# A change to a kernel

A Trainium2 kernel in Tile for eight cores. Each change is traced through the code before it is run; then its result is given, and at the end why.

## The inputs

From the reference program:

~~~python
D_MODEL = 1024
BATCH = 1
SEQ = 512
DEPTH = 1
NSA_HEADS = 16
NSA_KV_GROUPS = 4
NSA_Q_PER_GROUP = NSA_HEADS // NSA_KV_GROUPS
NSA_HEAD_DIM = 64
CMP_BLOCK = 32
CMP_STRIDE = 16
CMP_HIDDEN = 4 * NSA_HEAD_DIM
SEL_BLOCK = 64
SEL_TOPK = 8
WINDOW = 512
Q_BLOCK = 64
SSM_D_INNER = 2 * D_MODEL
SSM_HEAD_DIM = 64
SSM_HEADS = SSM_D_INNER // SSM_HEAD_DIM
SSM_GROUPS = 4
SSM_STATE = 128
SSM_CONV = 4
SSM_CHUNK = 128
FFN_HIDDEN = 2816
FFN_CONV = 3
Q_W = NSA_HEADS * NSA_HEAD_DIM
KV_W = NSA_KV_GROUPS * NSA_HEAD_DIM
NSA_GATE_W = 3 * NSA_HEADS
SSM_BC_W = SSM_GROUPS * SSM_STATE
SSM_XBC_W = SSM_D_INNER + 2 * SSM_BC_W
IN_SIZES = (Q_W, KV_W, KV_W, KV_W, KV_W, KV_W, KV_W, NSA_GATE_W, SSM_D_INNER, SSM_XBC_W, SSM_HEADS, D_MODEL, D_MODEL)
IN_W = Q_W + 6 * KV_W + NSA_GATE_W + SSM_D_INNER + SSM_XBC_W + SSM_HEADS + 2 * D_MODEL
EPS = 1e-6
NEG_INF = -1e30
kernel_name = 'hybrid_nsa_ssd_convglu_block'
~~~

The reference program's inputs, by name, type and shape, before any split over the cores:

~~~text
x: bfloat16 [1, 512, 1024]
norm1_w: bfloat16 [1, 1024]
w_in: bfloat16 [1, 1024, 9808]
nsa_q_gain: bfloat16 [1, 64]
nsa_k_gain: bfloat16 [1, 3, 64]
cmp_pe_k: bfloat16 [1, 32, 64]
cmp_pe_v: bfloat16 [1, 32, 64]
cmp_wk1: bfloat16 [1, 2048, 256]
cmp_wk2: bfloat16 [1, 256, 64]
cmp_wv1: bfloat16 [1, 2048, 256]
cmp_wv2: bfloat16 [1, 256, 64]
ssm_conv_w: bfloat16 [1, 4, 3072]
ssm_conv_b: bfloat16 [1, 3072]
ssm_dt_bias: bfloat16 [1, 32]
ssm_a_log: bfloat16 [1, 32]
ssm_d: bfloat16 [1, 32]
ssm_norm_w: bfloat16 [1, 2048]
w_proj_a: bfloat16 [1, 1024, 1024]
w_proj_b: bfloat16 [1, 2048, 1024]
w_out: bfloat16 [1, 1024, 1024]
norm2_w: bfloat16 [1, 1024]
ffn_w_up: bfloat16 [1, 1024, 5632]
ffn_conv_w: bfloat16 [1, 3, 5632]
ffn_conv_b: bfloat16 [1, 5632]
ffn_w_down: bfloat16 [1, 2816, 1024]
~~~

## The kernel

This version passes the check below.

~~~python
import numpy as np
import ml_dtypes
import concourse.bass as bass
from concourse import mybir
from concourse.kernels.custom_comms.mesh import tile_mesh_allgather_device, tile_mesh_alltoall_device
BF = mybir.dt.bfloat16
F32 = mybir.dt.float32
AF = mybir.ActivationFunctionType
ALU = mybir.AluOpType
AX = mybir.AxisListType
NEG = -1e30
EPS = 1e-6
def input_shard_spec():
    return {}
def _consts():
    bf = ml_dtypes.bfloat16
    i = np.arange(128)
    ident = np.eye(128)
    m1 = np.where(i[None, :] > i[:, None], NEG, 0.0)
    tgt = (i[:, None] > i[None, :]).astype(float)
    tle = (i[:, None] <= i[None, :]).astype(float)
    ones = np.ones((128, 128))
    bd = (i[:, None] // 64 == i[None, :] // 64).astype(float)
    c = np.arange(32)
    t = np.arange(512)
    cend = 16 * c + 31
    vis = (t[:, None] >= cend[None, :]) & (c[None, :] < 31)
    cm1 = np.where(vis, 0.0, NEG).reshape(4, 128, 32).transpose(1, 0, 2).reshape(128, 128)
    big = np.concatenate([ident, m1, tgt, tle, ones, bd, cm1], axis=1).astype(bf)
    cm2 = np.where(vis, 0.0, NEG).T.astype(bf)
    kaug = np.zeros((32, 512 + 512 + 32))
    for r in range(3):
        kaug[r, 0:512] = t - 256
        kaug[r, 512:1024] = t - 256
        kaug[r, 1024:1056] = cend - 256
    kaug[3, 0:512] = 1.0
    kaug[4, 512:1024] = 1.0
    kaug[5, 1024:1056] = 1.0
    slq = np.zeros((8, 32, 2, 512), dtype=np.float32)
    sla = np.zeros((8, 2, 32), dtype=np.float32)
    for p in range(8):
        for h in range(2):
            s = np.float32(2.0 ** (-8.0 * (2 * p + h + 1) / 16))
            rem = float(s)
            for r in range(3):
                v = float(np.float32(rem).astype(bf))
                rem -= v
                slq[p, r, h, :] = v
                sla[p, h, r] = v
    return big, cm2, kaug.astype(bf), slq.astype(bf), sla.reshape(8, 64).astype(bf)
def kernel(tc, ins, outs):
    from contextlib import ExitStack
    nc = tc.nc
    G8 = [list(range(8))]
    sy = nc.sync
    V, A, PE, PL = nc.vector, nc.scalar, nc.tensor, nc.gpsimd
    SET_LN = "natural_log_exp_and_others"
    bigc, cm2c, kaugc, slqc, slac = _consts()
    bigd = nc.inline_tensor(bigc, name="c_big")
    cm2d = nc.inline_tensor(cm2c, name="c_cm2")
    kaugd = nc.inline_tensor(kaugc, name="c_kaug")
    slqd = nc.inline_tensor(slqc, name="c_slq")
    slad = nc.inline_tensor(slac, name="c_sla")
    w_in = ins["w_in"][0]
    gates, opener = {}, {}
    def link(d, o):
        tc.add_manual_dep(d.ins, o.ins.name, mybir.DependencyInfo(mybir.DependencyClass.Sync, mybir.DependencyReason.DATA))
    def gated(key, out, in_):
        d = sy.dma_start(out=out, in_=in_)
        if key in opener:
            link(d, opener[key])
        gates.setdefault(key, []).append(d)
    def open_gate(key, inst):
        opener[key] = inst
        for d in gates.get(key, ()):
            link(d, inst)
    g_kc, g_b, g_a = "kc", "b", "a"
    def a2a(dst, src):
        tile_mesh_alltoall_device(tc, dst, src, "R p S f -> S p R f", replica_groups=G8)
    def ag(dst, src):
        tile_mesh_allgather_device(tc, dst, src, "R p f -> S p R f", replica_groups=G8)
    with ExitStack() as st:
        kp = tc.keep_in_program_order
        def pre_table(name):
            kp(A.preload_act_table_set(name))
        sb = st.enter_context(tc.tile_pool(name="sb", bufs=1, side="left"))
        e1, e2 = ExitStack(), ExitStack()
        pe1 = e1.enter_context(tc.tile_pool(name="e1", bufs=1, side="left", reuse_waits="tile"))
        pe2 = e2.enter_context(tc.tile_pool(name="e2", bufs=1, side="right", reuse_waits="tile"))
        wk = e2.enter_context(tc.tile_pool(name="wk", bufs=2, side="right", reuse_waits="tile"))
        psA = st.enter_context(tc.tile_pool(name="psA", bufs=6, space=bass.MemoryType.PSUM))
        psB = st.enter_context(tc.tile_pool(name="psB", bufs=2, space=bass.MemoryType.PSUM))
        def T(shape, dt, name):
            return sb.tile(shape, dt, name=name)
        def T1(shape, dt, name):
            return pe1.tile(shape, dt, name=name)
        def T2(shape, dt, name):
            return pe2.tile(shape, dt, name=name)
        def bank(pool=psA, tag="bk"):
            return pool.tile([128, 512], F32, name="bk", tag=tag)
        xt = T1([128, 4, 1024], BF, "xt")
        xs_ap = ins["x"][0].rearrange("(t p) d -> p t d", p=128)
        cb = T([128, 7 * 128], BF, "cb")
        A.dma_start(out=cb[:, 0:128], in_=bigd[:, 0:128])
        for t in range(4):
            (sy if t % 2 else A).dma_start(out=xt[:, t, :], in_=xs_ap[:, t, :])
        ident, m1, tgt, tle, ones, bd, cm1 = [cb[:, 128 * i:128 * i + 128] for i in range(7)]
        PM = T([8, 128], BF, "PM")
        PQ = T([2, 128], BF, "PQ")
        PP = T([16, 128], BF, "PP")
        R = {"n1w": 0, "kg": 8, "qg": 9, "pe": 10}
        PC = T([5, 512], BF, "PC")
        sy.dma_start(out=PM[0:8, :], in_=ins["norm1_w"][0].rearrange("(k p) -> k p", p=128))
        psp = sy.partition_id()
        par = psp & 1
        grp2 = psp & 6
        def wload(name, segs, eng=sy):
            n = sum(s[1] for s in segs)
            w = T1([128, 8, n], BF, name)
            o = 0
            for off, c in segs:
                eng.dma_start(out=w[:, :, o:o + c],
                              in_=w_in[:, bass.ds(off, c)].rearrange("(k p) c -> p k c", p=128))
                o += c
            return w
        A.dma_start(out=cb[:, 128:896], in_=bigd[:, 128:896])
        wkk = wload("wkk", [(grp2 * 32 + 1536, 64), (grp2 * 32 + 2048, 64)])
        wq = wload("wq", [(psp * 128, 128)])
        sy.dma_start(out=PQ[0:1, :], in_=ins["nsa_k_gain"][0:1, 1:3, :].rearrange("a b d -> a (b d)"))
        for h in range(2):
            sy.dma_start(out=PQ[1:2, 64 * h:64 * h + 64], in_=ins["nsa_q_gain"][0:1, :])
        KT = [T2([96, 512], BF, "KTs"), T2([96, 512], BF, "KTw"), T2([96, 32], BF, "KTc")]
        QT1 = T2([96, 2, 512], BF, "QT1")
        QT2 = T2([96, 2, 512], BF, "QT2")
        sy.dma_start(out=QT1[64:96, :, :], in_=slqd[bass.ds(psp, 1), :, :, :].rearrange("a r h q -> r (a h) q"))
        slab = T([128, 2, 32], BF, "slab")
        sy.dma_start(out=slab[:].rearrange("p a b -> p (a b)"), in_=slad[bass.ds(psp, 1), :].broadcast_to([128, 64]))
        wv = wload("wv", [(grp2 * 32 + 1792, 64), (grp2 * 32 + 2304, 64), (psp * 6 + 2560, 6), (psp * 4 + 7728, 4)])
        dtb = T([128, 12], BF, "dtb")
        for i, nm in enumerate(("ssm_dt_bias", "ssm_a_log", "ssm_d")):
            sy.dma_start(out=dtb[:, 4 * i:4 * i + 4], in_=ins[nm][0:1, bass.ds(psp * 4, 4)].broadcast_to([128, 4]))
        wxs = wload("wxs", [(psp * 256 + 4656, 256)])
        cwv, cbv = ins["ssm_conv_w"][0], ins["ssm_conv_b"]
        for src, r, n in ((cwv, 0, 4), (cbv, 4, 1)):
            sy.dma_start(out=PC[r:r + n, 0:256], in_=src[:, bass.ds(psp * 256, 256)])
            sy.dma_start(out=PC[r:r + n, 256:512].rearrange("r (a c) -> r a c", a=2),
                         in_=src[:, 2048:3072].rearrange("r (a c) -> r a c", a=2)[:, :, bass.ds(grp2 * 64, 128)])
        wkc = wload("wkc", [(par * 256 + grp2 * 32 + 1024, 64)])
        w1 = T1([128, 16, 256], BF, "w1")
        w2 = T1([128, 2, 64], BF, "w2")
        for cnd, a, b in ((par == 0, "cmp_wk1", "cmp_wk2"), (par == 1, "cmp_wv1", "cmp_wv2")):
            sy.dma_start(out=w1[:], in_=ins[a][0].rearrange("(j p) c -> p j c", p=128), cond=cnd)
            sy.dma_start(out=w2[:], in_=ins[b][0].rearrange("(j p) c -> p j c", p=128), cond=cnd)
        sy.dma_start(out=PP[:], in_=ins["cmp_pe_k"][0].rearrange("(j u) d -> j (u d)", u=2), cond=par == 0)
        sy.dma_start(out=PP[:], in_=ins["cmp_pe_v"][0].rearrange("(j u) d -> j (u d)", u=2), cond=par == 1)
        wB = wload("wB", [(grp2 * 64 + 6704, 128)])
        wC = wload("wC", [(grp2 * 64 + 7216, 128)])
        wz = wload("wz", [(psp * 256 + 2608, 256)])
        cm2 = T([32, 512], BF, "cm2")
        kcg = T([32, 64], BF, "kcg")
        wg = wload("wg", [(psp * 256 + 7760, 256)])
        xo = T([64, 1024], BF, "xo")
        sy.dma_start(out=xo[:], in_=ins["x"][0, bass.ds(psp * 64, 64), :])
        PM2 = T([128, 128], BF, "PM2")
        PL.memset(PM2[:], 0.0)
        R2 = {"n2w": 0, "snw": 8, "fw": 12, "fb": 30}
        sy.dma_start(out=PM2[0:8, :], in_=ins["norm2_w"][0].rearrange("(k p) -> k p", p=128))
        sy.dma_start(out=PM2[8:10, :], in_=ins["ssm_norm_w"][0, bass.ds(psp * 256, 256)].rearrange("(i p) -> i p", p=128))
        FW = (128, 128, 96)
        for gv in range(2):
            for i in range(3):
                sy.dma_start(out=PM2[12 + 9 * gv + 3 * i:15 + 9 * gv + 3 * i, 0:FW[i]],
                             in_=ins["ffn_conv_w"][0, :, bass.ds(psp * 352 + 2816 * gv + 128 * i, FW[i])])
            sy.dma_start(out=PM2[30 + 3 * gv:32 + 3 * gv, :],
                         in_=ins["ffn_conv_b"][0, bass.ds(psp * 352 + 2816 * gv, 256)].rearrange("(i p) -> i p", p=128))
            sy.dma_start(out=PM2[32 + 3 * gv:33 + 3 * gv, 0:96],
                         in_=ins["ffn_conv_b"][0:1, bass.ds(psp * 352 + 2816 * gv + 256, 96)])
        ppl = PL.partition_id()
        pdv = V.partition_id()
        pre_table(SET_LN)
        ss = T([128, 4], F32, "ss")
        mh = T([128, 4], F32, "mh")
        PL.memset(mh[:], -0.5)
        epsb = T([128, 1], F32, "epsb")
        PL.memset(epsb[:], EPS)
        onf = T([128, 128], F32, "onf")
        PL.memset(onf[:], 1.0)
        idf = T([128, 128], F32, "idf")
        V.tensor_copy(idf[:], ident)
        PMT = T([128, 128], F32, "PMT")
        PCT = T([128, 4, 8], F32, "PCT")
        hT = T1([128, 8, 512], BF, "hT")
        def tp(dst, src, n, cols=128):
            b = bank()
            bb = b[:, 0:64].bitcast(BF)[0:cols, 0:n]
            PE.transpose(bb, src, ident[0:n, 0:n])
            V.tensor_copy(dst, bb)
        def pc(name, i=0, n=1):
            return PMT[:, R[name] + i:R[name] + i + n]
        tp(PMT[:, 0:8], PM[:], 8)
        xb = [bank() for _ in range(4)]
        xv = [b[:].bitcast(BF).rearrange("p (k q) -> p k q", k=2) for b in xb]
        for t in range(4):
            for k in range(8):
                PE.transpose(xv[k // 2][:, k % 2, 128 * t:128 * t + 128], xt[:, t, 128 * k:128 * k + 128], ident)
            jk = wk.tile([128, 512], F32, name="jk", tag="jk")
            if t % 2 == 0:
                A.activation(jk[:].bitcast(BF), xt[:, t, :], AF.Square, accum_out=ss[:, t:t + 1])
            else:
                V.scalar_tensor_tensor(jk[:].bitcast(BF), xt[:, t, :], 1.0, xt[:, t, :], ALU.mult, ALU.mult, accum_out=ss[:, t:t + 1])
        rs = T([128, 4], F32, "rs")
        V.tensor_scalar(rs[:], ss[:], 1.0 / 1024, EPS, ALU.mult, ALU.add)
        PL.tensor_tensor(rs[:], rs[:], mh[:], ALU.pow)
        dg1 = wk.tile([128, 512], F32, name="jk", tag="jk")
        b = bank()
        for t in range(4):
            V.tensor_scalar(dg1[:, 128 * t:128 * t + 128], idf[:], rs[:, t:t + 1], None, ALU.mult)
            PE.matmul(b[:, 128 * t:128 * t + 128], onf[:], dg1[:, 128 * t:128 * t + 128], start=True, stop=True)
        rb = T1([128, 512], F32, "rb")
        A.copy(rb[:], b[:])
        for k in range(8):
            if k % 3 == 2:
                xw = wk.tile([128, 512], F32, name="jk", tag="jk")
                A.activation(xw[:], xv[k // 2][:, k % 2, :], AF.Copy, scale=pc("n1w", k))
                PL.tensor_tensor(hT[:, k, :], xw[:], rb[:], ALU.mult)
            else:
                V.scalar_tensor_tensor(hT[:, k, :], xv[k // 2][:, k % 2, :], pc("n1w", k), rb[:], ALU.mult, ALU.mult)
        def proj(w, c0, n=128):
            b = bank()
            for k in range(8):
                PE.matmul(b[0:n, :], w[:, k, c0:c0 + n], hT[:, k, :], start=k == 0, stop=k == 7)
            return b
        for i, (o, n) in enumerate(((0, 512), (512, 512), (1024, 32))):
            kp(A.dma_start(out=KT[i][64:96, :], in_=kaugd[:, o:o + n]))
        kp(A.dma_start(out=cm2[:], in_=cm2d[:, :]))
        kp(A.dma_start(out=kcg[:], in_=ins["nsa_k_gain"][0:1, 0, :].broadcast_to([32, 64])))
        tp(PMT[:, 8:10], PQ[:], 2)
        qgs = T([128, 1], F32, "qgs")
        V.tensor_scalar(qgs[:], pc("qg"), 0.125, None, ALU.mult)
        qk = [proj(wkk, 0), proj(wq, 0)]
        for b, gain, dsts in ((qk[0], pc("kg"), (KT[0][0:64, :], KT[1][0:64, :])),
                              (qk[1], qgs[:], (QT1[0:64, 0, :], QT1[0:64, 1, :]))):
            sq = wk.tile([128, 512], BF, name="sq", tag="sq")
            A.activation(sq[:], b[:], AF.Square)
            b2 = bank(psB, "ov")
            PE.matmul(b2[:], bd, sq[:], start=True, stop=True)
            ms = wk.tile([128, 512], F32, name="ms", tag="ms")
            kp(A.activation(ms[:], b2[:], AF.Ln, scale=1.0 / 64, bias=epsb[:]))
            A.activation(ms[:], ms[:], AF.Exp, scale=-0.5)
            for h in range(2):
                s = slice(64 * h, 64 * h + 64)
                V.scalar_tensor_tensor(dsts[h], b[s, :], gain[s, :], ms[s, :], ALU.mult, ALU.mult)
        for h in range(2):
            PL.tensor_copy(QT2[0:64, h, :], QT1[0:64, h, :])
        Vt = T2([128, 4, 2, 65], BF, "Vt")
        PL.memset(Vt[:, :, :, 64:65], 1.0)
        gdt = T([128, 4, 10], F32, "gdt")
        for t in range(4):
            b = bank()
            for k in range(8):
                PE.matmul(b[:, 0:138], hT[:, k, 128 * t:128 * t + 128], wv[:, k, :], start=k == 0, stop=k == 7)
            V.tensor_copy(gdt[:, t, :], b[:, 128:138])
            A.copy(Vt[:, t, :, 0:64], b[:, 0:128].rearrange("p (a d) -> p a d", a=2))
        dtx = T([128, 4, 4], F32, "dtx")
        dta = T([128, 4, 4], F32, "dta")
        dt = T([128, 4, 4], F32, "dt")
        adt = T([128, 4, 4], F32, "adt")
        ah = T([128, 2, 16], BF, "ah")
        ahf = T([128, 2, 16], F32, "ahf")
        aneg = T([128, 4], F32, "aneg")
        dtbf = T([128, 12], F32, "dtbf")
        V.tensor_copy(dtbf[:], dtb[:])
        sd = T([128, 2], F32, "sd")
        for hh in range(2):
            PL.tensor_copy(sd[64 * hh:64 * hh + 64, :], dtbf[64 * hh:64 * hh + 64, 8 + hh:12:2])
        kp(A.activation(aneg[:], dtbf[:, 4:8], AF.Exp))
        V.tensor_tensor(dtx[:], gdt[:, :, 6:10], dtbf[:, 0:4].unsqueeze(1).broadcast_to([128, 4, 4]), ALU.add)
        kp(A.activation(dta[:], dtx[:], AF.Abs))
        A.activation(dta[:], dta[:], AF.Exp, scale=-1.0)
        kp(A.activation(dta[:], dta[:], AF.Ln, bias=1.0))
        V.scalar_tensor_tensor(dt[:], dtx[:], 0.0, dta[:], ALU.max, ALU.add)
        V.scalar_tensor_tensor(adt[:], dt[:], -1.0, aneg[:].unsqueeze(1).broadcast_to([128, 4, 4]), ALU.mult, ALU.mult)
        adf = adt[:].rearrange("p a b -> p (a b)")
        V.tensor_copy(ah[:, 0, :], adf)
        V.tensor_tensor(ah[:, 1, :], adf, ah[:, 0, :], ALU.subtract)
        V.tensor_copy(ahf[:], ah[:])
        gsg = T([128, 4, 6], F32, "gsg")
        kp(A.activation(gsg[:], gdt[:, :, 0:6], AF.Exp, scale=-1.0))
        V.tensor_scalar(gsg[:], gsg[:], 1.0, None, ALU.add)
        V.reciprocal(gsg[:], gsg[:])
        dgs = T1([128, 16, 128], BF, "dgs")
        for i in range(4):
            tp(PCT[:, i, 0:5], PC[:, 128 * i:128 * i + 128], 5)
        for i in range(4):
            for j in range(4):
                if i == 1:
                    A.activation(dgs[:, 4 * i + j, :], ident, AF.Copy, scale=PCT[:, i, j:j + 1])
                else:
                    (PL if i > 1 else V).tensor_scalar(dgs[:, 4 * i + j, :], ident, PCT[:, i, j:j + 1], None, ALU.mult)
        xT = T2([128, 4, 512], BF, "xT")
        pre = T1([128, 4, 515], BF, "pre")
        PL.memset(pre[:, :, 0:3], 0.0)
        wsrc = [(wxs, 0), (wxs, 128), (wB, 0), (wC, 0)]
        def conv(i):
            b2 = bank()
            for j in range(4):
                PE.matmul(b2[:], dgs[:, 4 * i + j, :], pre[:, i, j:j + 512], start=j == 0, stop=j == 3)
            A.activation(xT[:, i, :], b2[:], AF.Silu, bias=PCT[:, i, 4:5])
        kcv = T([32, 2, 64], BF, "kcv")
        Vc = T([32, 65], BF, "Vc")
        PL.memset(Vc[:, 64:65], 1.0)
        kss = T([32, 2], F32, "kss")
        kcn = T([32, 64], BF, "kcn")
        def att_kc():
            open_gate(g_kc, V.tensor_copy(kcv[:], kcr[:, bass.ds(pdv & 6, 2), :]))
            V.tensor_copy(Vc[:, 0:64], kcv[:, 1, :])
            V.scalar_tensor_tensor(kcn[:], kcv[:, 0, :], 1.0, kcv[:, 0, :], ALU.mult, ALU.mult, accum_out=kss[:, 0:1])
            V.tensor_scalar(kss[:, 1:2], kss[:, 0:1], 1.0 / 64, EPS, ALU.mult, ALU.add)
            PL.tensor_tensor(kss[:, 1:2], kss[:, 1:2], mh[0:32, 0:1], ALU.pow)
            V.scalar_tensor_tensor(kcn[:], kcv[:, 0, :], kss[:, 1:2], kcg[:], ALU.mult, ALU.mult)
            b = bank()
            PE.transpose(b[0:64, 0:16].bitcast(BF), kcn[:], ident[0:32, 0:32])
            V.tensor_copy(KT[2][0:64, :], b[0:64, 0:16].bitcast(BF))
        KO = (0, 512, 896, 1152)
        AUG = T2([128, 4, 2, 32], BF, "AUG")
        PL.tensor_copy(AUG[:], slab[:].unsqueeze(1).broadcast_to([128, 4, 2, 32]))
        PT = T2([128, 4, 1280], BF, "PT")
        PTc = T2([32, 2, 512], BF, "PTc")
        def att_p1c():
            b = bank()
            for h in range(2):
                for t in range(4):
                    o = b[:, 32 * (4 * h + t):32 * (4 * h + t) + 32]
                    PE.matmul(o, QT1[0:67, h, 128 * t:128 * t + 128], KT[2][0:67, :], start=True, stop=False)
                    PE.matmul(o, ident, cm1[:, 32 * t:32 * t + 32], start=False, stop=True)
            for h in range(2):
                V.tensor_reduce(AUG[:, :, h, 5], b[:, 128 * h:128 * h + 128].rearrange("p (t c) -> p t c", t=4), AX.X, ALU.max, negate=True)
        def att_p1(h, br):
            for t in range(4):
                b = bank()
                PE.matmul(b[:, 0:128 * t + 128], QT1[0:67, h, 128 * t:128 * t + 128], KT[br][0:67, 0:128 * t + 128], start=True, stop=False)
                PE.matmul(b[:, 128 * t:128 * t + 128], ident, m1, start=False, stop=True)
                V.tensor_reduce(AUG[:, t, h, 3 + br:4 + br], b[:, 0:128 * t + 128], AX.X, ALU.max, negate=True)
        def att_aug(h):
            b = bank()
            bv = b[64:96, 0:256].bitcast(BF)
            for t in range(4):
                PE.transpose(bv[:, 128 * t:128 * t + 128], AUG[:, t, h, :], ident)
            V.tensor_copy(QT2[64:96, h, :], bv)
        def att_p2(h, br):
            for kt in range(4):
                w = 512 - 128 * kt
                b = bank()
                PE.matmul(b[:, 0:w], KT[br][0:70, 128 * kt:128 * kt + 128], QT2[0:70, h, 128 * kt:512], start=True, stop=False)
                PE.matmul(b[:, 0:128], m1, ident, start=False, stop=True)
                A.activation(PT[:, 2 * h + br, KO[kt]:KO[kt] + w], b[:, 0:w], AF.Exp)
        def att_p2c(h):
            b = bank()
            PE.matmul(b[0:32, :], KT[2][0:70, :], QT2[0:70, h, :], start=True, stop=False)
            PE.matmul(b[0:32, :], ident[0:32, 0:32], cm2[:], start=False, stop=True)
            A.activation(PTc[:, h, :], b[0:32, :], AF.Exp)
        sna = T2([128, 8, 64], BF, "sna")
        vis0 = T([128, 1], F32, "vis0")
        V.tensor_scalar(vis0[:], cm1[:, 0:1], -1e29, None, ALU.is_gt)
        def att_pv(t):
            b = bank()
            for h in range(2):
                o = b[:, 65 * (3 * h):65 * (3 * h) + 65]
                PE.matmul(o, PTc[:, h, 128 * t:128 * t + 128], Vc[:], start=True, stop=True)
                for br in range(2):
                    o = b[:, 65 * (3 * h + 1 + br):65 * (3 * h + 1 + br) + 65]
                    for kt in range(t + 1):
                        PE.matmul(o, PT[:, 2 * h + br, KO[kt] + 128 * (t - kt):KO[kt] + 128 * (t - kt) + 128], Vt[:, kt, br, :], start=kt == 0, stop=kt == t)
            ov = b[:, 0:390].rearrange("p (i d) -> p i d", i=6)
            rc = wk.tile([128, 6], F32, name="rc", tag="rc")
            V.reciprocal(rc[:], ov[:, :, 64])
            V.tensor_tensor(rc[:], rc[:], gsg[:, t, :], ALU.mult)
            if t == 0:
                V.tensor_scalar(rc[:, 0:6:3], rc[:, 0:6:3], vis0[:], None, ALU.mult)
            tm = wk.tile([128, 6, 64], F32, name="tm", tag="tm")
            V.tensor_tensor(tm[:], ov[:, :, 0:64], rc[:].unsqueeze(2).broadcast_to([128, 6, 64]), ALU.mult)
            tv = tm[:].rearrange("p (h r) d -> p h r d", h=2)
            ya = wk.tile([128, 2, 64], BF, name="ya", tag="ya")
            y2 = wk.tile([128, 2, 64], F32, name="y2", tag="y2")
            PL.tensor_tensor(y2[:], tv[:, :, 0, :], tv[:, :, 1, :], ALU.add)
            PL.tensor_tensor(ya[:], y2[:], tv[:, :, 2, :], ALU.add)
            b = bank()
            bv = b[:, 0:64].bitcast(BF)
            PE.transpose(bv, ya[:].rearrange("p a b -> p (a b)"), ident)
            V.tensor_copy(sna[:, 2 * t:2 * t + 2, :], bv.rearrange("p (s f) -> p s f", s=2))
        prev = T2([128, 3, 256], F32, "prev")
        prb = T2([128, 3, 256], BF, "prb")
        ysb = T2([128, 2, 512], F32, "ysb")
        def ssd_state(c):
            b = bank()
            PE.matmul(b[:, 0:256], Bt[:, c, :], xdd[:, c].rearrange("p h d -> p (h d)"), start=True, stop=True)
            if c == 0:
                V.tensor_copy(prev[:, 0, :], b[:, 0:256])
            else:
                pt = wk.tile([128, 256], F32, name="pt", tag="pt")
                PL.tensor_tensor(pt[:].rearrange("p (h d) -> p h d", h=4), prev[:, c - 1, :].rearrange("p (h d) -> p h d", h=4),
                                 ed[:, 2, c, :].unsqueeze(2).broadcast_to([128, 4, 64]), ALU.mult)
                V.tensor_tensor(prev[:, c, :], pt[:], b[:, 0:256], ALU.add)
            PL.tensor_copy(prb[:, c, :], prev[:, c, :])
        mts = []
        sgs = []
        def ssd_sg(c):
            sg = T2([128, 2, 4, 128], BF, f"sg{c}")
            PL.tensor_tensor(sg[:, 0], tle.unsqueeze(1).broadcast_to([128, 4, 128]),
                             ah[:, 0, 4 * c:4 * c + 4].unsqueeze(2).broadcast_to([128, 4, 128]), ALU.mult)
            for h in range(4):
                V.tensor_scalar(sg[:, 1, h, :], tle, ahf[:, 1, 4 * c + h:4 * c + h + 1], None, ALU.mult)
            sgs.append(sg)
        def ssd_a(c):
            cs = slice(128 * c, 128 * c + 128)
            sg = sgs[c]
            b2 = bank()
            PE.matmul(b2[:, 0:128], xT[:, 2, cs], xT[:, 3, cs], start=True, stop=True)
            cbm = wk.tile([128, 128], BF, name="cbm", tag="cbm")
            V.tensor_tensor(cbm[:], b2[:, 0:128], tle, ALU.mult)
            b = bank()
            for q in (1, 0):
                PE.matmul(b[:], tgt, sg[:, q].rearrange("p h l -> p (h l)"), start=q == 1, stop=q == 0)
            dc = wk.tile([128, 4, 128], BF, name="dc", tag="dc")
            A.activation(dc[:].rearrange("p h l -> p (h l)"), b[:], AF.Exp)
            mt = wk.tile([128, 4, 128], BF, name="mt", tag="mt")
            V.tensor_tensor(mt[:], dc[:], cbm[:].unsqueeze(1).broadcast_to([128, 4, 128]), ALU.mult)
            mts.append(mt)
        def ssd_b(c):
            cs = slice(128 * c, 128 * c + 128)
            mt = mts[c]
            b3 = bank()
            for h in range(4):
                PE.matmul(b3[:, 64 * h:64 * h + 64], mt[:, h, :], xd[:, c, h, :], start=True, stop=True)
            yc = wk.tile([128, 256], BF, name="yc", tag="yc")
            if c:
                PE.matmul(b3[:, 256:512], xT[:, 3, cs], prb[:, c - 1, :], start=True, stop=True)
                yo = wk.tile([128, 256], F32, name="yo", tag="yo")
                V.tensor_tensor(yo[:].rearrange("p (h d) -> p h d", h=4), b3[:, 256:512].rearrange("p (h d) -> p h d", h=4),
                                ed[:, 0, c, :].unsqueeze(2).broadcast_to([128, 4, 64]), ALU.mult)
                V.tensor_tensor(yc[:], yo[:], b3[:, 0:256], ALU.add)
            else:
                V.tensor_copy(yc[:], b3[:, 0:256])
            b4 = bank()
            bv = b4[:, 0:128].bitcast(BF).rearrange("p (i l) -> p i l", i=2)
            for i in range(2):
                PE.transpose(bv[:, i, :], yc[:, 128 * i:128 * i + 128], ident)
            for i in range(2):
                V.scalar_tensor_tensor(ysb[:, i, cs], xT[:, i, cs], sd[:, i:i + 1], bv[:, i, :], ALU.mult, ALU.add)
        X2 = T1([128, 16, 32], BF, "X2")
        kcr = T([32, 8, 64], BF, "kcr")
        def compress_in():
            b = bank()
            for u in range(2):
                for k in range(8):
                    PE.matmul(b[64 * u:64 * u + 64, 0:256], wkc[:, k, :], hT[:, k, u::2], start=k == 0, stop=k == 7)
            bv = b[:, 0:256].rearrange("p (c j) -> p j c", j=8)
            V.tensor_copy(X2[:, 0:8, 0:31], bv[:, :, 0:31])
            V.tensor_copy(X2[:, 8:16, 0:31], bv[:, :, 1:32])
        def compress_mlp():
            tp(PMT[:, 10:26], PP[:], 16)
            V.tensor_copy(X2[:, :, 31], pc("pe", 0, 16))
            b = bank()
            for hb in range(2):
                for j in range(16):
                    PE.matmul(b[:, 32 * hb:32 * hb + 32], w1[:, j, 128 * hb:128 * hb + 128], X2[:, j, :], start=j == 0, stop=j == 15)
            hid = T([128, 2, 32], F32, "hid")
            hie = T([128, 2, 32], F32, "hie")
            hib = T([128, 2, 32], BF, "hib")
            bv = b[:, 0:64].rearrange("p (a c) -> p a c", a=2)
            hpe = T([128, 2], F32, "hpe")
            V.tensor_copy(hpe[:], bv[:, :, 31])
            V.tensor_tensor(hid[:], bv, hpe[:].unsqueeze(2).broadcast_to([128, 2, 32]), ALU.add)
            A.activation(hib[:], hid[:], AF.Silu)
            b = bank()
            for hb in range(2):
                PE.matmul(b[0:32, 0:64], hib[:, hb, :], w2[:, hb, :], start=hb == 0, stop=hb == 1)
            kcs = T([32, 64], BF, "kcs")
            V.tensor_copy(kcs[:], b[0:32, 0:64])
            ag(kcr[:], kcs[:])
        def xproj(i):
            b = proj(*wsrc[i])
            (V.tensor_copy if i % 2 else A.copy)(pre[:, i, 3:515], b[:])
        pre_table("silu_and_others")
        xproj(0)
        att_p1(0, 0)
        xproj(1)
        conv(0)
        att_p1(0, 1)
        ssd_sg(0)
        compress_in()
        conv(1)
        compress_mlp()
        xproj(2)
        att_p1(1, 0)
        ssd_sg(1)
        xproj(3)
        conv(2)
        att_p1(1, 1)
        ssd_sg(2)
        conv(3)
        ssd_sg(3)
        zs = T2([128, 2, 512], BF, "zs")
        for i in range(2):
            b = proj(wz, 128 * i)
            A.activation(zs[:, i, :], b[:], AF.Silu)
        pre_table(SET_LN)
        PMT2 = T([128, 128], F32, "PMT2")
        b = bank()
        bb = b[:, 0:64].bitcast(BF)
        PE.transpose(bb, PM2[:], ident)
        V.tensor_copy(PMT2[:], bb)
        def pc2(name, i=0, n=1):
            return PMT2[:, R2[name] + i:R2[name] + i + n]
        b = bank()
        for i, m in enumerate((tle, tgt, ones)):
            for q in range(2):
                PE.matmul(b[:, 16 * i:16 * i + 16], m, ah[:, q, :], start=q == 0, stop=q == 1)
        ed = T2([128, 3, 4, 4], F32, "ed")
        A.activation(ed[:].rearrange("p a b c -> p (a b c)"), b[:, 0:48], AF.Exp)
        xd = T2([128, 4, 4, 64], BF, "xd")
        xdd = T2([128, 3, 4, 64], BF, "xdd")
        Bt = T2([128, 3, 128], BF, "Bt")
        for c in range(4):
            cs = slice(128 * c, 128 * c + 128)
            b = bank()
            bv = b[:, 0:192].bitcast(BF)
            for i in range(3 if c < 3 else 2):
                PE.transpose(bv[:, 128 * i:128 * i + 128], xT[:, i, cs], ident)
            V.tensor_tensor(xd[:, c], bv[:, 0:256].rearrange("p (h d) -> p h d", h=4),
                            dt[:, c, :].unsqueeze(2).broadcast_to([128, 4, 64]), ALU.mult)
            if c < 3:
                A.copy(Bt[:, c, :], bv[:, 256:384])
                PL.tensor_tensor(xdd[:, c], xd[:, c], ed[:, 1, c, :].unsqueeze(2).broadcast_to([128, 4, 64]), ALU.mult)
        ssd_a(0)
        ssd_a(1)
        att_kc()
        att_p1c()
        ssd_state(0)
        ssd_state(1)
        ssd_state(2)
        att_aug(0)
        att_p2(0, 0)
        ssd_b(0)
        ssd_a(2)
        att_aug(1)
        att_p2(0, 1)
        ssd_b(1)
        ssd_a(3)
        gs = T2([128, 8, 2, 64], BF, "gs")
        for i in range(2):
            b = proj(wg, 128 * i)
            A.copy(gs[:, :, i, :], b[:].rearrange("p (s f) -> p s f", s=8))
        gr = T([128, 8, 2, 64], BF, "gr")
        a2a(gr[:].rearrange("p r a f -> p r (a f)"), gs[:].rearrange("p r a f -> p r (a f)"))
        wpb = T([128, 16, 1024], BF, "wpb")
        for c in range(8):
            gated(g_kc, out=wpb[:, 2 * c:2 * c + 2, :],
                         in_=ins["w_proj_b"][0, 256 * c:256 * c + 256, :].rearrange("(k p) c -> p k c", p=128))
        wpa = T([128, 8, 1024], BF, "wpa")
        for c in range(4):
            gated(g_kc, out=wpa[:, 2 * c:2 * c + 2, :],
                         in_=ins["w_proj_a"][0, 256 * c:256 * c + 256, :].rearrange("(k p) c -> p k c", p=128))
        e1.close()
        pl1 = st.enter_context(tc.tile_pool(name="l1", bufs=1, side="left", reuse_waits="tile"))
        wo = pl1.tile([128, 8, 1024], BF, name="wo")
        for c in range(4):
            gated(g_b, out=wo[:, 2 * c:2 * c + 2, :],
                         in_=ins["w_out"][0, 256 * c:256 * c + 256, :].rearrange("(k p) c -> p k c", p=128))
        wu = pl1.tile([128, 8, 2, 352], BF, name="wu")
        for c in range(2):
            for gv in range(2):
                gated(g_a, out=wu[:, 4 * c:4 * c + 4, gv, :],
                             in_=ins["ffn_w_up"][0, 512 * c:512 * c + 512, bass.ds(psp * 352 + 2816 * gv, 352)].rearrange("(k p) c -> p k c", p=128))
        wd = pl1.tile([128, 3, 1024], BF, name="wd")
        for i in range(3):
            gated(g_a, out=wd[0:FW[i], i, :], in_=ins["ffn_w_down"][0, bass.ds(psp * 352 + 128 * i, FW[i]), :])
        att_p2(1, 0)
        ssd_b(2)
        ssd_b(3)
        yz = ysb
        yq = T2([128, 2, 512], BF, "yq")
        snb = T2([128, 8, 3, 64], BF, "snb")
        b = bank(psB, "ov")
        for i in range(2):
            PL.tensor_tensor(yz[:, i, :], ysb[:, i, :], zs[:, i, :], ALU.mult) if i else V.tensor_tensor(yz[:, i, :], ysb[:, i, :], zs[:, i, :], ALU.mult)
            A.activation(yq[:, i, :], yz[:, i, :], AF.Square)
            PE.matmul(b[:], ones, yq[:, i, :], start=i == 0, stop=i == 1)
            V.tensor_scalar(snb[:, :, 1 + i - 1, :], yz[:, i, :].rearrange("p (s f) -> p s f", s=8), pc2("snw", i), None, ALU.mult)
        A.copy(snb[:, :, 2, :], b[:].rearrange("p (s f) -> p s f", s=8))
        rcb = T([128, 8, 3, 64], BF, "rcb")
        a2a(rcb[:].rearrange("p r a f -> p r (a f)"), snb[:].rearrange("p r a f -> p r (a f)"))
        att_p2(1, 1)
        att_p2c(0)
        att_p2c(1)
        sq4 = T([128, 4, 64], F32, "sq4")
        rv = rcb[:, :, 2, :].rearrange("p (g u) f -> p g u f", u=2)
        open_gate(g_b, V.tensor_tensor(sq4[:], rv[:, :, 0, :], rv[:, :, 1, :], ALU.add))
        A.activation(sq4[:], sq4[:], AF.Ln, scale=1.0 / 512, bias=epsb[:])
        A.activation(sq4[:], sq4[:], AF.Exp, scale=-0.5)
        yn = T([128, 8, 2, 64], BF, "yn")
        for u in range(2):
            V.tensor_tensor(yn[:].rearrange("p (g u) i f -> p g u i f", u=2)[:, :, u],
                            rcb[:].rearrange("p (g u) i f -> p g u i f", u=2)[:, :, u, 0:2, :],
                            sq4[:].unsqueeze(2).broadcast_to([128, 4, 2, 64]), ALU.mult)
        bb_ = bank(psB, "ov")
        for j in range(8):
            for k in range(16):
                PE.matmul(bb_[:, 64 * j:64 * j + 64], wpb[:, k, 128 * j:128 * j + 128], yn[:, k // 2, k % 2, :], start=k == 0, stop=k == 15)
        for t in range(4):
            att_pv(t)
        rca = T([128, 8, 64], BF, "rca")
        rcg = T([128, 1], BF, "rcg")
        a2a(rca[:], sna[:])
        e2.close()
        pf = st.enter_context(tc.tile_pool(name="pf", bufs=1, side="right", reuse_waits="tile"))
        def TF(shape, dt, name):
            return pf.tile(shape, dt, name=name)
        gt = TF([128, 16, 64], F32, "gt")
        gtf = gt[:].rearrange("p a f -> p (a f)")
        A.activation(gtf, gr[:].rearrange("p r a f -> p (r a f)"), AF.Exp, scale=-1.0)
        A.activation(gtf, gtf, AF.Ln, bias=1.0)
        A.activation(gtf, gtf, AF.Exp, scale=-1.0)
        xTo = TF([128, 8, 64], F32, "xTo")
        b = bank()
        bv = b[:, 0:256].bitcast(BF).rearrange("p (k q) -> p k q", k=8)
        for k in range(8):
            PE.transpose(bv[:, k, :], xo[:, 128 * k:128 * k + 128], ident[0:64, 0:64])
        V.tensor_copy(xTo[:], bv)
        fdg = TF([128, 18, 128], BF, "fdg")
        for i in range(18):
            V.tensor_scalar(fdg[:, i, :], ident, pc2("fw", i), None, ALU.mult)
        ma = TF([128, 512], F32, "ma")
        mb = TF([128, 512], F32, "mb")
        mg = TF([128, 8, 64], BF, "mg")
        V.tensor_tensor(mb[:], bb_[:], gt[:, 8:16, :].rearrange("p a f -> p (a f)"), ALU.mult)
        ba = bank()
        for j in range(8):
            for k in range(8):
                PE.matmul(ba[:, 64 * j:64 * j + 64], wpa[:, k, 128 * j:128 * j + 128], rca[:, k, :], start=k == 0, stop=k == 7)
        open_gate(g_a, PL.tensor_copy(rcg[:], rca[:, 0, 0:1]))
        V.tensor_tensor(ma[:], ba[:], gt[:, 0:8, :].rearrange("p a f -> p (a f)"), ALU.mult)
        V.tensor_tensor(mg[:].rearrange("p a f -> p (a f)"), ma[:], mb[:], ALU.add)
        b = bank()
        for j in range(8):
            for k in range(8):
                PE.matmul(b[:, 64 * j:64 * j + 64], wo[:, k, 128 * j:128 * j + 128], mg[:, k, :], start=k == 0, stop=k == 7)
        x2 = TF([128, 8, 64], F32, "x2")
        x2f = x2[:].rearrange("p a f -> p (a f)")
        V.tensor_tensor(x2f, b[:], xTo[:].rearrange("p a f -> p (a f)"), ALU.add)
        x2q = TF([128, 8, 64], BF, "x2q")
        A.activation(x2q[:].rearrange("p a f -> p (a f)"), x2f, AF.Square)
        x2w = TF([128, 8, 64], F32, "x2w")
        V.tensor_tensor(x2w[:], x2[:], pc2("n2w", 0, 8).unsqueeze(2).broadcast_to([128, 8, 64]), ALU.mult)
        b = bank()
        for k in range(8):
            PE.matmul(b[:, 0:64], ones, x2q[:, k, :], start=k == 0, stop=k == 7)
        r2 = TF([128, 64], F32, "r2")
        A.activation(r2[:], b[:, 0:64], AF.Ln, scale=1.0 / 1024, bias=epsb[:])
        A.activation(r2[:], r2[:], AF.Exp, scale=-0.5)
        pre_table("silu_and_others")
        h2 = [TF([128, 4, 64], BF, f"h2{c}") for c in range(2)]
        h2a = [TF([128, 8, 4, 64], BF, f"h2a{c}") for c in range(2)]
        for c in range(2):
            V.tensor_tensor(h2[c][:], x2w[:, 4 * c:4 * c + 4, :], r2[:].unsqueeze(1).broadcast_to([128, 4, 64]), ALU.mult)
            ag(h2a[c][:].rearrange("p r k f -> p r (k f)"), h2[c][:].rearrange("p k f -> p (k f)"))
        x2b = TF([128, 2, 8, 64], BF, "x2b")
        V.tensor_copy(x2b[:, 0], x2[:])
        V.tensor_tensor(x2b[:, 1], x2[:], x2b[:, 0], ALU.subtract)
        fpre = TF([128, 6, 514], BF, "fpre")
        PL.memset(fpre[:, :, 0:2], 0.0)
        act = TF([128, 3, 512], BF, "act")
        ub = [bank() for _ in range(6)]
        for c in range(2):
            for n in range(6):
                i, gv = n // 2, n % 2
                w = FW[i]
                for k in range(4):
                    PE.matmul(ub[n][0:w, :].rearrange("p (r f) -> p r f", r=8), wu[:, 4 * c + k, gv, 128 * i:128 * i + w],
                              h2a[c][:, :, k, :], start=c == 0 and k == 0, stop=c == 1 and k == 3)
                if c == 1:
                    (A.copy if gv == 0 else V.tensor_copy)(fpre[0:w, n, 2:514], ub[n][0:w, :])
        for i in range(3):
            w = FW[i]
            cps = []
            for gv in range(2):
                b2 = bank(psB, "ov")
                for j in range(3):
                    PE.matmul(b2[0:w, :], fdg[0:w, 9 * gv + 3 * i + j, 0:w], fpre[0:w, 2 * i + gv, j:j + 512], start=j == 0, stop=j == 2)
                cps.append(b2)
            sg = TF([128, 512], BF, f"fs{i}")
            A.activation(sg[0:w, :], cps[0][0:w, :], AF.Silu, bias=pc2("fb", i)[0:w, :])
            V.scalar_tensor_tensor(act[0:w, i, :], cps[1][0:w, :], pc2("fb", 3 + i)[0:w, :], sg[0:w, :], ALU.add, ALU.mult)
        dsn = [TF([128, 8, 4, 64], BF, f"dsn{c}") for c in range(2)]
        drc = [TF([128, 8, 4, 64], BF, f"drc{c}") for c in range(2)]
        fin = [TF([128, 8, 256], BF, f"fin{c}") for c in range(2)]
        fo = [TF([128, 256], BF, f"fo{c}") for c in range(2)]
        for c in range(2):
            for jj in range(4):
                j = 4 * c + jj
                b = bank()
                for i in range(3):
                    PE.matmul(b[:], wd[0:FW[i], i, 128 * j:128 * j + 128], act[0:FW[i], i, :], start=i == 0, stop=i == 2)
                (A.copy if jj % 2 else V.tensor_copy)(dsn[c][:, :, jj, :], b[:].rearrange("p (s f) -> p s f", s=8))
            a2a(drc[c][:].rearrange("p r a f -> p r (a f)"), dsn[c][:].rearrange("p r a f -> p r (a f)"))
        for c in range(2):
            b = bank()
            for jj in range(2):
                o = [b[64 * hh:64 * hh + 64, 128 * jj:128 * jj + 128] for hh in range(2)]
                for q in range(2):
                    for hh in range(2):
                        PE.matmul(o[hh], x2b[:, q, 4 * c + 2 * hh + jj, :], ident, start=q == 0, stop=False)
                for r in range(8):
                    for hh in range(2):
                        PE.matmul(o[hh], drc[c][:, r, 2 * hh + jj, :], ident, start=False, stop=r == 7)
            V.tensor_copy(fo[c][:], b[:, 0:256])
            ag(fin[c][:], fo[c][:])
            ov = outs[0][0].rearrange("(r p) c -> p r c", p=64)
            for hh in range(2):
                o = 512 * c + 256 * hh
                (sy if hh else A).dma_start(out=ov[:, :, o:o + 256], in_=fin[c][64 * hh:64 * hh + 64, :, :])
~~~

## The check

Each version is built for the chip and then run in the instruction-level simulator with its race detector on. The run must end, and the outputs must be finite and agree with the reference within bounds. A version can fail by a data race, a semaphore race, a deadlock, NaN or inf, wrong values, a read of memory that it has not written, or a refusal by the build. The simulator fills memory that was never written with NaN and refuses most reads of bytes that still belong to an earlier tile. Tile gives a tile its slot at its first write; tiles of one tag take their slots in the order in which the code first writes them, while other ready work may be reordered; a deadlock over slots is found when the kernel is built.

## Change 1, to the kernel above

~~~diff
--- before.py
+++ after.py
@@ -362,6 +362,7 @@
         sna = T2([128, 8, 64], BF, "sna")
         vis0 = T([128, 1], F32, "vis0")
         V.tensor_scalar(vis0[:], cm1[:, 0:1], -1e29, None, ALU.is_gt)
+        pvb, yas = [], []
         def att_pv(t):
             b = bank()
             for h in range(2):
@@ -371,7 +372,9 @@
                     o = b[:, 65 * (3 * h + 1 + br):65 * (3 * h + 1 + br) + 65]
                     for kt in range(t + 1):
                         PE.matmul(o, PT[:, 2 * h + br, KO[kt] + 128 * (t - kt):KO[kt] + 128 * (t - kt) + 128], Vt[:, kt, br, :], start=kt == 0, stop=kt == t)
-            ov = b[:, 0:390].rearrange("p (i d) -> p i d", i=6)
+            pvb.append(b)
+        def att_norm(t):
+            ov = pvb[t][:, 0:390].rearrange("p (i d) -> p i d", i=6)
             rc = wk.tile([128, 6], F32, name="rc", tag="rc")
             V.reciprocal(rc[:], ov[:, :, 64])
             V.tensor_tensor(rc[:], rc[:], gsg[:, t, :], ALU.mult)
@@ -380,14 +383,16 @@
             tm = wk.tile([128, 6, 64], F32, name="tm", tag="tm")
             V.tensor_tensor(tm[:], ov[:, :, 0:64], rc[:].unsqueeze(2).broadcast_to([128, 6, 64]), ALU.mult)
             tv = tm[:].rearrange("p (h r) d -> p h r d", h=2)
-            ya = wk.tile([128, 2, 64], BF, name="ya", tag="ya")
+            ya = T2([128, 2, 64], BF, f"ya{t}")
             y2 = wk.tile([128, 2, 64], F32, name="y2", tag="y2")
-            PL.tensor_tensor(y2[:], tv[:, :, 0, :], tv[:, :, 1, :], ALU.add)
-            PL.tensor_tensor(ya[:], y2[:], tv[:, :, 2, :], ALU.add)
-            b = bank()
+            V.tensor_tensor(y2[:], tv[:, :, 0, :], tv[:, :, 1, :], ALU.add)
+            V.tensor_tensor(ya[:], y2[:], tv[:, :, 2, :], ALU.add)
+            yas.append(ya)
+        def att_out(t):
+            b = bank(psB, "ov")
             bv = b[:, 0:64].bitcast(BF)
-            PE.transpose(bv, ya[:].rearrange("p a b -> p (a b)"), ident)
-            V.tensor_copy(sna[:, 2 * t:2 * t + 2, :], bv.rearrange("p (s f) -> p s f", s=2))
+            PE.transpose(bv, yas[t][:].rearrange("p a b -> p (a b)"), ident)
+            A.copy(sna[:, 2 * t:2 * t + 2, :], bv.rearrange("p (s f) -> p s f", s=2))
         prev = T2([128, 3, 256], F32, "prev")
         prb = T2([128, 3, 256], BF, "prb")
         ysb = T2([128, 2, 512], F32, "ysb")
@@ -405,7 +410,7 @@
         mts = []
         sgs = []
         def ssd_sg(c):
-            sg = T2([128, 2, 4, 128], BF, f"sg{c}")
+            sg = T2([128, 2, 4, 128], BF, f"sg{c}") if c < 3 else sgs[0]
             PL.tensor_tensor(sg[:, 0], tle.unsqueeze(1).broadcast_to([128, 4, 128]),
                              ah[:, 0, 4 * c:4 * c + 4].unsqueeze(2).broadcast_to([128, 4, 128]), ALU.mult)
             for h in range(4):
@@ -423,16 +428,17 @@
                 PE.matmul(b[:], tgt, sg[:, q].rearrange("p h l -> p (h l)"), start=q == 1, stop=q == 0)
             dc = wk.tile([128, 4, 128], BF, name="dc", tag="dc")
             A.activation(dc[:].rearrange("p h l -> p (h l)"), b[:], AF.Exp)
-            mt = wk.tile([128, 4, 128], BF, name="mt", tag="mt")
+            mt = T2([128, 4, 128], BF, f"mt{c}")
             V.tensor_tensor(mt[:], dc[:], cbm[:].unsqueeze(1).broadcast_to([128, 4, 128]), ALU.mult)
             mts.append(mt)
+        ycs = []
         def ssd_b(c):
             cs = slice(128 * c, 128 * c + 128)
             mt = mts[c]
             b3 = bank()
             for h in range(4):
                 PE.matmul(b3[:, 64 * h:64 * h + 64], mt[:, h, :], xd[:, c, h, :], start=True, stop=True)
-            yc = wk.tile([128, 256], BF, name="yc", tag="yc")
+            yc = T2([128, 256], BF, f"yc{c}")
             if c:
                 PE.matmul(b3[:, 256:512], xT[:, 3, cs], prb[:, c - 1, :], start=True, stop=True)
                 yo = wk.tile([128, 256], F32, name="yo", tag="yo")
@@ -441,6 +447,10 @@
                 V.tensor_tensor(yc[:], yo[:], b3[:, 0:256], ALU.add)
             else:
                 V.tensor_copy(yc[:], b3[:, 0:256])
+            ycs.append(yc)
+        def ssd_b2(c):
+            cs = slice(128 * c, 128 * c + 128)
+            yc = ycs[c]
             b4 = bank()
             bv = b4[:, 0:128].bitcast(BF).rearrange("p (i l) -> p i l", i=2)
             for i in range(2):
@@ -486,20 +496,19 @@
         att_p1(0, 0)
         xproj(1)
         conv(0)
+        compress_in()
         att_p1(0, 1)
+        xproj(2)
+        conv(1)
         ssd_sg(0)
-        compress_in()
-        conv(1)
-        compress_mlp()
-        xproj(2)
         att_p1(1, 0)
-        ssd_sg(1)
         xproj(3)
         conv(2)
+        compress_mlp()
         att_p1(1, 1)
+        ssd_sg(1)
+        conv(3)
         ssd_sg(2)
-        conv(3)
-        ssd_sg(3)
         zs = T2([128, 2, 512], BF, "zs")
         for i in range(2):
             b = proj(wz, 128 * i)
@@ -536,17 +545,24 @@
         ssd_a(1)
         att_kc()
         att_p1c()
+        ssd_a(2)
         ssd_state(0)
+        ssd_sg(3)
         ssd_state(1)
         ssd_state(2)
         att_aug(0)
+        att_aug(1)
+        ssd_b(0)
+        ssd_a(3)
+        ssd_b(1)
         att_p2(0, 0)
-        ssd_b(0)
-        ssd_a(2)
-        att_aug(1)
+        ssd_b2(0)
+        ssd_b(2)
+        ssd_b2(1)
+        ssd_b(3)
         att_p2(0, 1)
-        ssd_b(1)
-        ssd_a(3)
+        ssd_b2(2)
+        ssd_b2(3)
         gs = T2([128, 8, 2, 64], BF, "gs")
         for i in range(2):
             b = proj(wg, 128 * i)
@@ -576,8 +592,6 @@
         for i in range(3):
             gated(g_a, out=wd[0:FW[i], i, :], in_=ins["ffn_w_down"][0, bass.ds(psp * 352 + 128 * i, FW[i]), :])
         att_p2(1, 0)
-        ssd_b(2)
-        ssd_b(3)
         yz = ysb
         yq = T2([128, 2, 512], BF, "yq")
         snb = T2([128, 8, 3, 64], BF, "snb")
@@ -609,6 +623,9 @@
                 PE.matmul(bb_[:, 64 * j:64 * j + 64], wpb[:, k, 128 * j:128 * j + 128], yn[:, k // 2, k % 2, :], start=k == 0, stop=k == 15)
         for t in range(4):
             att_pv(t)
+            att_norm(t)
+        for t in range(4):
+            att_out(t)
         rca = T([128, 8, 64], BF, "rca")
         rcg = T([128, 1], BF, "rcg")
         a2a(rca[:], sna[:])
~~~

### Trace

1. The diff, hunk by hunk.
 - `att_pv` splits into `att_pv` (matmuls; bank kept in `pvb`), `att_norm` (rc, tm, y2, ya) and `att_out` (transpose into psB tag `ov`, `A.copy` to `sna`).
 - `ya` leaves wk for four pe2 tiles `ya0..3`; two adds move from PL to V.
 - `ssd_sg(3)` writes the tile of `sgs[0]` instead of a new `sg3`.
 - `mt` and `yc` leave wk (2 slots each) for `mt0..3` and `yc0..3` in pe2.
 - `ssd_b` splits; `ssd_b2` holds the transpose and the `ysb` write.
 - Calls are reordered: compress_in, xproj(2), compress_mlp, ssd_sg, ssd_a(2), ssd_a(3), att_aug(1), ssd_b.
 - The tail runs pv/norm for t = 0..3, then four `att_out`.

2. List indices. `pvb`, `yas` and `ycs` are appended for t or c = 0,1,2,3 and read at the same index. `mts` is filled by ssd_a in the order 0, 1, 2, 3, and `ssd_b(3)` follows `ssd_a(3)`. For sgs, `ssd_sg(0)`, (1), (2) append three entries; `ssd_sg(3)` appends `sgs[0]` as entry 3. `ssd_a(3)` reads `sgs[3]`, which is tile sg0. All names exist before their reads.

3. Does rewriting sg0 destroy data still needed? The code order is `ssd_a(0)`, `ssd_a(1)`, `ssd_a(2)`, `ssd_sg(3)`, `ssd_a(3)`. The only reader of the old contents is the `tgt` matmul pair of `ssd_a(0)`. It precedes the rewrite, on another engine, and Tile tracks write-after-read on one tile. The rewrite covers `sg[:, 0]` and all four heads of `sg[:, 1]`, so no c = 0 element survives. The values for c = 3 come from `ah[:, 0, 12:16]` and `ahf[:, 1, 12..15]`, both written early.

4. Early reads in the SSD chain. `ssd_b(c)` for c = 1, 2, 3 reads `prb[:, c - 1, :]`, written by ssd_state(0..2), all traced before `ssd_b(0)`. `ed` and `xd` are filled before `ssd_a(0)`. `ssd_a(2)` needs xT rows 2 and 3, written by conv(2) and conv(3). `yz = ysb` is overwritten in place only after `ssd_b2(3)` in trace order, and each `ysb[:, i, cs]` is written by then: c = 0 and 1 around `ssd_b(2)`/`ssd_b(3)`, c = 2 and 3 after `att_p2(0, 1)`.

5. Attention moves. `att_aug(1)` now precedes `att_p2(0, 0)`. Its columns come from slab (whole AUG), att_p1(1, 0), att_p1(1, 1) and att_p1c, all earlier. It writes `QT2[64:96, 1, :]`, which the h = 0 pass does not read. `compress_in` reads wkc and hT and writes columns 0..30 of X2; `compress_mlp` adds column 31 before its matmuls. Its Silu stays between the two `pre_table` calls. `att_kc`, the reader of `kcr`, still follows the gather.

6. wk slots. Removed tags are mt, ya and yc. `dc` and `cbm` still have two slots, each released by the mt multiply of its own trip; rc, tm and y2 are consumed within `att_norm(t)`. No holder waits for a later slot. The psA bank of `att_pv(t)` is last read by the `tm` multiply of `att_norm(t)`, before the bank of t + 1 is asked for in code.

7. psB: can `att_out` deadlock? The tag `ov` has 2 banks. Up to att_out its tiles run: two in the q/k norm, one for the SSM norm sum, `bb_`, then four from att_out. `bb_` is held until `V.tensor_tensor(mb[:], bb_[:], ...)`, and `mb` and `gt` lie in pf, which may reuse e2 bytes, so that read may wait for `sna` and thus for every att_out. With slots taken strictly in rotation, the second att_out would want the bank of `bb_` and the loop would close. Slots come from a free pool, however: the SSM sum's bank is freed by its `A.copy` to `snb`. out0 takes it, `A.copy` to `sna` frees it, then out1, out2 and out3 take it in turn. One bank suffices and nothing waits on `bb_`.

8. Operands of the new instructions. `A.copy(sna[:, 2t:2t+2, :], bv...)` reads bf16 [128, 2, 64] from PSUM and writes bf16 SBUF; the Trainium skill's PSUM page lets ScalarE read any dtype at element alignment. The two V adds take fp32 SBUF operands on 128 partitions from quadrant 0. The transpose writes bf16 at a bank's start with even unit runs, a legal layout. No PL instruction gains a PSUM operand.

9. Space. Growth is small but the code is already large, so the bytes per partition are added, rounded to 32.
 - sb: 71,200, of which wpb 32,768, wpa 16,384, rcb 3,072, and `hie` 256.
 - e1: xt 8,192, wkk and wq 4,096, wv 2,208, wxs 4,096, wkc 1,024, w1 8,192, w2 256, wB and wC 4,096, wz and wg 8,192, hT 8,192, rb 2,048, dgs 4,096, pre 4,128, X2 1,024: 59,840.
 - pe2 before: 55,840; wk before: 2 × 12,320 = 24,640.
 The sum before is 211,520. The change adds 4,096 (mt) + 2,048 (yc) + 1,024 (ya) − 2,048 (sg3) − 2 × (1,024 + 512 + 256) = +1,536, which gives 213,056.

10. Does 213,056 exceed the room? The skill's SBUF page gives about 208 KiB usable: 212,992, which is 64 bytes less. But `hie` is never written, and a tile gets its slot at its first write, so its 256 bytes need not be placed: 212,800, with 192 to spare. Whether a never-written tile counts in its pool's size, and whether the collective helpers take SBUF, is not printed. The sum alone therefore decides neither way. Sharing sg0 saves exactly the 2 KiB without which 214,848 would clearly not fit.

11. After e2.close, pf is about 70 KiB on the right against sb plus l1, about 105 KB on the left, so it is not the peak. The collectives keep their order: ag of kc, a2a of gs, a2a of snb, a2a of sna. The gates `g_kc`, `g_b` and `g_a` are opened by the same instructions.

12. Weighing. No ordering, value or bank fault appeared. The riskiest new access is the rewrite of sg0 by `ssd_sg(3)`, closed by its place after `ssd_a(0)` and before `ssd_a(3)` on one tracked tile. The psB turn-taking is closed by the free bank that the `A.copy` into `snb` leaves. What remains is a build refusal over a few dozen bytes. The forecast is a pass, with space as the main doubt.

Verdict before the run: it passes the check (chance of passing: 75 in 100).

### Result

The version was refused by the build.

~~~text
ValueError: Not enough space for pool "wk" with 20.5625 kb per partition, max_allocated=0 in MemoryType.SB. There was 20.34375 kb per partition left
Pool allocated at kernel.py:107
~~~

## Trying a fix

The build refuses pool `wk`: it needs 20.5625 kb per partition, 21,056 bytes, and 20.34375 kb, 20,832 bytes, are left, so 224 bytes are missing. Two slots of jk, sq, ms, rc, tm, y2, pt, cbm, dc and yo make 2 × 10,528 = 21,056, so `wk` itself shrank by 3,584. The `T2` tiles grew by 4,096 (`mt`), 2,048 (`yc`) and 1,024 (`ya`) less 2,048 for sg3: 5,120, a net 1,536. Step 10 left this open. A repair should free at least 224 bytes outside the unwritten `hie`, whose accounting is unsettled. `mt` is the largest addition, and `mt0` is last read by `ssd_b(0)`, before `ssd_a(3)` in the code; c = 3 can take it, as `sgs[0]` is shared.

~~~diff
--- before.py
+++ after.py
@@ -429,5 +429,5 @@
             dc = wk.tile([128, 4, 128], BF, name="dc", tag="dc")
             A.activation(dc[:].rearrange("p h l -> p (h l)"), b[:], AF.Exp)
-            mt = T2([128, 4, 128], BF, f"mt{c}")
+            mt = T2([128, 4, 128], BF, f"mt{c}") if c < 3 else mts[0]
             V.tensor_tensor(mt[:], dc[:], cbm[:].unsqueeze(1).broadcast_to([128, 4, 128]), ALU.mult)
             mts.append(mt)
~~~

Dropping `mt3` frees 1,024 bytes against 224 missing, so 800 stay spare. The mt multiply of `ssd_a(3)` must now wait for the four `ssd_b(0)` matmuls, which Tile tracks on the shared tile; they need nothing from c = 3. `mts[3]` is then the same tile and `ssd_b(3)` reads the new values. The refusal came before any run, so a hidden fault, chiefly in the `ov` banks, remains possible but unlikely. Chance of passing: 88 in 100.

The patched version passed the check.

The run confirms that the shared tile closes the shortage and that no second fault was hidden behind the refusal; the patched version was not run on a chip. The patch cures the fault for the check. It gives up the separate fourth `mt` tile: the multiply of `ssd_a(3)` now waits for the matmuls of `ssd_b(0)`. Another place is `yc3`, which could take `yc0` after `ssd_b2(0)` and free 512 bytes.

## Why change 1 failed

The per-partition bytes of SBUF run out. The rule is in the message: a pool is refused when its whole size exceeds what the other pools leave.

What protected these lines before the change was a spare of 1,312 bytes, with the other pools unchanged: `mt`, `ya` and `yc` then cost two slots each in `wk`, however many trips ran. One slot per trip in `pe2` used that spare up and more.

On a chip. The build refuses this version, so no program exists and nothing reaches a chip.

The trace in hindsight. Step 10 went wrong. Step 9 had the decisive number, 213,056, already 64 bytes above 212,992. Step 10 then took `hie` out: "so its 256 bytes need not be placed: 212,800, with 192 to spare". It treated the time at which a tile receives its slot as if it fixed how much a pool reserves, checked that nowhere, and called the sum undecided. The forecast nevertheless settled on a pass.

The message puts the room below the 212,992 bytes that step 10 took. The other pools recount to 192,000 bytes, and 192,000 + 20,832 is 212,832, 160 below 212,992. Without `hie` it would be 212,576. Which holds, and what takes the difference, is not printed. The skill's figure is itself only "≈208 KiB usable", so a spare of 192 bytes was no margin. The 64-byte excess of the plain sum was the sign available before the run.

Steps 3 to 7 raised no fault; the patched version keeps their orders of `sg0` and `ov`, and it passed.

To carry over. When a change makes any pool larger, for instance by turning tags of a rotating pool into one tile per trip, add every pool live at once at full size, including tiles that are declared but never written. If the plain sum passes the approximate limit of 208 KiB, forecast a refusal instead of looking for bytes to discount. A sum only a few hundred bytes below that limit is no assurance of a pass.
